# A change to a kernel

A Trainium2 kernel in raw Bass. Each change is traced through the code before it is run; then its result is given, and at the end why.

## The inputs

From the reference program:

~~~python
D_MODEL = 1024
BATCH = 1
SEQ = 256
DEPTH = 2
DEC_BATCH = 8
DEC_SEQ = 1
PAST_LEN = 1024
PAGE_SIZE = 128
N_A_LAYERS = DEPTH // 2
N_B_LAYERS = DEPTH - N_A_LAYERS
CHUNK = 128
D_SGU = 2 * D_MODEL
SGU_GROUPS = 8
SGU_GROUP_DIM = D_SGU // SGU_GROUPS
N_HEADS = 16
QK_NOPE_DIM = 128
QK_ROPE_DIM = 64
V_HEAD_DIM = 128
Q_LORA_RANK = 384
KV_LORA_RANK = 256
ROPE_THETA = 10000.0
D_FF = -(-8 * D_MODEL // (3 * 256)) * 256
ATTN_SCALE = (QK_NOPE_DIM + QK_ROPE_DIM) ** -0.5
EPS = 1e-6
Q_BLOCK = 128
kernel_name = "yoco_chunk_sgu_mla_decoder_step"
_drawn_inputs = setup_inputs
def setup_inputs(seed: int = 0) -> dict:
    key = jax.random.key(seed)
    ks = jax.random.split(key, 26)
    f32 = jnp.float32
    def w(k, shape, fan_in):
        return jax.random.normal(k, shape, f32) * fan_in ** -0.5
    def gain(k, shape):
        return 1.0 + 0.05 * jax.random.normal(k, shape, f32)
    n_pages = PAST_LEN // PAGE_SIZE
    n_used = DEC_BATCH * n_pages
    n_phys = n_used + max(1, n_used // 4)
    perm = jax.random.permutation(ks[3], n_phys)[:n_used]
    page_table = perm.reshape(DEC_BATCH, n_pages).astype(jnp.int32)
    return {
        "x_prompt": jax.random.normal(ks[0], (BATCH, SEQ, D_MODEL), f32),
        "x_sample": jax.random.normal(ks[1], (DEC_BATCH, DEC_SEQ, D_MODEL), f32),
        "cache_kv_latent": jax.random.normal(ks[2], (n_phys, PAGE_SIZE, KV_LORA_RANK), f32),
        "cache_k_rope": jax.random.normal(ks[4], (n_phys, PAGE_SIZE, QK_ROPE_DIM), f32),
        "page_table": page_table,
        "norm_mix": gain(ks[5], (DEPTH, D_MODEL)),
        "sgu_w_in": w(ks[6], (N_A_LAYERS, D_MODEL, 2 * D_SGU), D_MODEL),
        "sgu_v_norm": gain(ks[7], (N_A_LAYERS, D_SGU)),
        "sgu_w_s": 0.5 * w(ks[8], (N_A_LAYERS, SGU_GROUPS, CHUNK, CHUNK), CHUNK),
        "sgu_b_s": 1.0 + 0.1 * jax.random.normal(ks[9], (N_A_LAYERS, SGU_GROUPS, CHUNK), f32),
        "sgu_w_out": w(ks[10], (N_A_LAYERS, D_SGU, D_MODEL), D_SGU),
        "norm_ffn": gain(ks[11], (DEPTH, D_MODEL)),
        "ffn_w_in": w(ks[12], (DEPTH, D_MODEL, 2 * D_FF), D_MODEL),
        "ffn_w_out": w(ks[13], (DEPTH, D_FF, D_MODEL), D_FF),
        "kv_norm": gain(ks[14], (D_MODEL,)),
        "w_dkv": w(ks[15], (D_MODEL, KV_LORA_RANK + QK_ROPE_DIM), D_MODEL),
        "kv_latent_norm": gain(ks[16], (KV_LORA_RANK,)),
        "w_uk": w(ks[17], (KV_LORA_RANK, N_HEADS, QK_NOPE_DIM), KV_LORA_RANK),
        "w_uv": w(ks[18], (KV_LORA_RANK, N_HEADS, V_HEAD_DIM), KV_LORA_RANK),
        "w_dq": w(ks[19], (N_B_LAYERS, D_MODEL, Q_LORA_RANK), D_MODEL),
        "q_norm": gain(ks[20], (N_B_LAYERS, Q_LORA_RANK)),
        "w_uq": w(ks[21], (N_B_LAYERS, Q_LORA_RANK, N_HEADS * (QK_NOPE_DIM + QK_ROPE_DIM)), Q_LORA_RANK),
        "w_o": w(ks[22], (N_B_LAYERS, N_HEADS * V_HEAD_DIM, D_MODEL), N_HEADS * V_HEAD_DIM),
        "final_norm": gain(ks[23], (D_MODEL,)),
    }
def setup_inputs(seed=0):
    import zlib
    import numpy as np
    out = dict(_drawn_inputs(seed))
    spreads = {}
    factors = {'q_norm': 8.0}
    for name, (base, spread) in spreads.items():
        noise = np.random.default_rng([zlib.crc32(name.encode()), seed]).standard_normal(out[name].shape)
        drawn = base * np.exp(spread * noise) if base else spread * noise
        out[name] = __import__('jax').numpy.asarray(drawn.astype(out[name].dtype))
    for name, factor in factors.items():
        out[name] = (out[name] * factor).astype(out[name].dtype)
    return out
~~~

## The kernel

This version passes the check below. Parts that the changes do not touch are left out, as marked.

~~~python
from contextlib import ExitStack
import numpy as np
import concourse.bass as bass
from concourse import mybir
F32 = mybir.dt.float32
F32R = mybir.dt.float32r
I32 = mybir.dt.int32
ACT = mybir.ActivationFunctionType
ALU = mybir.AluOpType
AX = mybir.AxisListType.X
P = 128
D = 1024
NP_, NS = 256, 8
T = NP_ + NS
KD = D // P
DS = 2048
KS = DS // P
# ... lines 18 to 20 left out
H = 16
PAIRS = H // 2
LAT, ROPE, NOPE = 256, 64, 128
KL = LAT // P
QR = 384
KQ = QR // P
PAGES, PHYS = 8, 80
# ... lines 28 to 35 left out
BLK = 8
SLAB = BLK * P
RING = 4
AHEAD = 3
BANKS = 4
FO = 3
X2_AT = 24736
STAGES = {}
# ... lines 44 to 47 left out
    STAGES[_name] = (_s, _n)
    _s += _slabs
    _n += _chunks
SLABS = _s
# ... lines 52 to 58 left out
def wait(eng, sem, c, i=0, k=0):
# ... lines 60 to 64 left out
def build(nc, xT, w_stream, w_uv, gains, v_gain, lat_gain, q_gain, wsT, ws00_in, bs, cosT, sinT, w_ukT, pages, table,
          y_out, c_out, kr_out, v_out):
    with ExitStack() as ctx:
        def sb(name, shape, dt=F32, c=ctx):
            return c.enter_context(nc.sbuf_tensor(name, shape, dt))
        def sem(name):
            return ctx.enter_context(nc.semaphore(name))
        ps = ctx.enter_context(nc.psum_tensor("ps", [P, 8, 512], F32))
# ... lines 73 to 81 left out
        Ra, Rc, yr, total, cosb, sinb = (work[:, x, :] for x in range(6))
# ... lines 83 to 89 left out
        gl = sb("gl", [P, KL, 1])
        gq = sb("gq", [P, KQ, 1])
        tab = sb("tab", [1, NS * PAGES], I32)
# ... lines 93 to 123 left out
        with ExitStack() as g:
            x2_gap = sb("x2_gap", [P, X2_AT], c=g)
            x2hi = sb("x2hi", [P, KD, T], F32R, g)
# ... lines 127 to 140 stand in the diff
        qns = sb("qns", [P, H, NS])
        swap = work[:, 6, 0:P]
        def parts(x):
            x = x.rearrange("p a b -> p (a b)")
            return (x[:, 0:3 * T].rearrange("p (a b) -> p a b", a=3),
                    x[:, 0:2 * NP_].rearrange("p (a b) -> p a b", a=2),
                    x[:, 3 * T:3 * T + 6 * P].rearrange("p (a b) -> p a b", a=2),
                    x[:, 3 * T + 6 * P:3 * T + 6 * P + 2 * NP_].rearrange("p (a b) -> p a b", a=2))
# ... lines 149 to 158 left out
        qrs = flat[:, 7 * T:7 * T + PAIRS * NS].rearrange("p (a s) -> p a s", a=PAIRS)
        last_pages = pg[:, BUFS - 1].rearrange("p g k -> p (g k)")
        ukT = last_pages[:, 0:H * LAT].rearrange("p (h c) -> p h c", h=H)
        uvraw = last_pages[:, 0:H * LAT].rearrange("p (h v) -> p h v", v=P)
        scratch = pg[:, 0].rearrange("p g k -> p (g k)")
        taken = [0]
        def room(p, n):
            taken[0] += n
            return scratch[0:p, taken[0] - n:taken[0]]
# ... lines 168 to 174 stand in the diff
        cNs = room(NS, LAT)
        selw = room(P, NS * H).rearrange("p (s h) -> p s h", s=NS)
        ols = room(P, KL * H * NS).rearrange("p (c h s) -> p c h s", c=KL, h=H)
        ov = room(P, 4 * P)
        olt = room(P, 2 * LAT)
        raw_ready = [sem(f"raw_ready{r}") for r in range(RING)]
        raw_first, hi_first, lo_first, xg_done, xga_done = map(sem, ("raw_first", "hi_first", "lo_first", "xg_done", "xga_done"))
        h_in = [sem(f"h_in{q}") for q in range(KD // 2)]
        gains_in, sgu_in, rope_in, uk_in, uv_in, tab_in = map(
            sem, ("gains_in", "sgu_in", "rope_in", "uk_in", "uv_in", "tab_in"))
        pages_ready = [sem(f"pages_ready{r}") for r in range(BUFS)]
        v_saved, ckr_saved, y_saved = map(sem, ("v_saved", "ckr_saved", "y_saved"))
        const_done, wsm_done = map(sem, ("const_done", "wsm_done"))
        hi_ready, lo_ready, slab_used = map(sem, ("hi_ready", "lo_ready", "slab_used"))
        psum_read = sem("psum_read")
        sq_done, acc_done, sum_done, root_done, norm_step, rms_ready = map(
            sem, ("sq_done", "acc_done", "sum_done", "root_done", "norm_step", "rms_ready"))
        xhi_done, xlo_done = map(sem, ("xhi_done", "xlo_done"))
        gelu_done, wshi_done, wslo_done, vsr_done, vs_done, vt_done, vthi_done, vtlo_done = map(
            sem, ("gelu_done", "wshi_done", "wslo_done", "vsr_done", "vs_done", "vt_done", "vthi_done", "vtlo_done"))
        mix_done, mixl_done, mixr_done, mbs_done, gt_done, ghi_done, glo_done = map(
# ... lines 196 to 203 stand in the diff
        q_done, qnhi_done, qlow_done, rope_cos, rope_sin, rope_swap, qr_done, qrhi_done, qrlo_done = map(
            sem, ("q_done", "qnhi_done", "qlow_done", "rope_cos", "rope_sin", "rope_swap", "qr_done", "qrhi_done", "qrlo_done"))
        qns_done, qrs_done, qsr_done, ql_done, qla_done, qlb_done, qlt_done, qsla_done, qslb_done = map(
            sem, ("qns_done", "qrs_done", "qsr_done", "ql_done", "qla_done", "qlb_done", "qlt_done", "qsla_done",
                  "qslb_done"))
        k_done, khi_done, klo_done, vhi_done, vlo_done = map(
            sem, ("k_done", "khi_done", "klo_done", "vhi_done", "vlo_done"))
        sc_done, max_done, nm_done, exp_done, ri_done, pn_done, pt_done, pthi_done, ptlo_done = map(
            sem, ("sc_done", "max_done", "nm_done", "exp_done", "ri_done", "pn_done", "pt_done", "pthi_done", "ptlo_done"))
        pv_done, ohi_done, olo_done = map(sem, ("pv_done", "ohi_done", "olo_done"))
        ssc_done, snm_done, sexp_done, spt_done, ptc_done, spv_done, os_done = map(
            sem, ("ssc_done", "snm_done", "sexp_done", "spt_done", "ptc_done", "spv_done", "os_done"))
        new_done, nst_done, nsn_done, cns_done, wz_done, mn_done, dd_done, ww_done, sum_step, wt_done = map(
            sem, ("new_done", "nst_done", "nsn_done", "cns_done", "wz_done", "mn_done", "dd_done", "ww_done",
                  "sum_step", "wt_done"))
        wnd_done, wtt_done, selw_done, ol_done, olc_done, olt_done, ols_done, uvs_done, ov_done, ovt_done, ohis_done, olos_done = map(
            sem, ("wnd_done", "wtt_done", "selw_done", "ol_done", "olc_done", "olt_done", "ols_done", "uvs_done", "ov_done", "ovt_done",
                  "ohis_done", "olos_done"))
        y_done, hg_done = map(sem, ("y_done", "hg_done"))
# ... lines 223 to 225 left out
        QA_S, QA_N = STAGES["qa"]
        PR_S = STAGES["pr"][0]
        WO_S = STAGES["wo"][0]
# ... lines 229 to 234 stand in the diff
            else:
                e.wait_ge(q_done, x + 1 - (x + 1) // BLK)
        def kr_ready(e):
            e.wait_ge(kr_done, 1)
        def turned_bank(p):
            return ps[:, 5 if p % 2 else 3, 0:T]
        def key_views(bank):
            return ps[:, bank, :].rearrange("p (b k) -> p b k", b=2)
        block = ctx.enter_context(nc.Block())
        @block.sync
        def _(sp):
            def load(c, i=0, k=0):
                wait(sp, lo_ready, c - RING + 1, i, k)
                sp.dma_start(raw[:, c % RING, :], w_stream[i * k + c if k else c]).then_inc(raw_ready[c % RING], 16)
            sp.dma_start(raw[:, 0, 0:SLAB // 2], w_stream[0][:, 0:SLAB // 2]).then_inc(raw_first, 16)
            sp.dma_start(h[:, 2:4, :], xT[:, 2:4, :]).then_inc(h_in[1], 16)
            sp.dma_start(raw[:, 0, SLAB // 2:SLAB], w_stream[0][:, SLAB // 2:SLAB]).then_inc(raw_ready[0], 16)
            sp.dma_start(h[:, 6:8, :], xT[:, 6:8, :]).then_inc(h_in[3], 16)
            for c in range(1, RING + 1):
                load(c)
            sp.dma_start(gv[:].rearrange("p k o -> p (k o)"), v_gain).then_inc(sgu_in, 16)
            sp.dma_start(wsraw[:], wsT).then_inc(sgu_in, 16)
            sp.dma_start(bsb[:].rearrange("p g t -> p (g t)"), bs).then_inc(sgu_in, 16)
            sp.dma_start(ws00[:].rearrange("p g o -> p (g o)"), ws00_in).then_inc(sgu_in, 16)
            load(RING + 1)
            sp.dma_start(cosb[:], cosT).then_inc(rope_in, 16)
            sp.dma_start(sinb[:], sinT).then_inc(rope_in, 16)
# ... lines 262 to 284 stand in the diff
                load(c)
            sp.wait_ge(ql_done, 2)
            load_pages(2)
            load(PR_S + 6)
            for s in range(3, NS):
                sp.wait_ge(spv_done, s - 2)
                load_pages(s)
                if s in (4, 5):
                    load(PR_S + 3 + s)
            sp.wait_ge(spv_done, NS - 2)
            sp.dma_start(uvraw, w_uv).then_inc(uv_in, 16)
# ... lines 296 to 302 left out
        def _(pool):
            def splits(first, last):
                def one(c, i=0, k=0):
                    wait(pool, hi_ready, c + 1, i, k)
                    pool.tensor_tensor(wlo[:, c % RING, :], raw[:, c % RING, :], whi[:, c % RING, :].bitcast(F32),
                                       ALU.subtract).then_inc(lo_ready, 1)
                n = (last - first) // RING
                if n > 1:
                    with pool.Fori(0, n) as i:
                        for c in range(RING):
                            one(first + c, i, RING)
                    first += n * RING
                for c in range(first, last):
                    one(c)
# ... lines 317 to 340 left out
            for c in range(2):
                for half, (ready, done) in enumerate(((hi_first, lo_first), (hi_ready, lo_ready))):
                    w = slice(half * SLAB // 2, (half + 1) * SLAB // 2)
                    pool.wait_ge(ready, c + 1)
                    pool.tensor_tensor(wlo[:, c, w], raw[:, c, w], whi[:, c, w].bitcast(F32), ALU.subtract).then_inc(done, 1)
            splits(2, LATER)
            for z in range(4):
                pool.tensor_copy(swap[:, 32 * z:32 * z + 32], ident[:, 32 * (z ^ 1):32 * (z ^ 1) + 32]).then_inc(swap_done, 1)
            pool.wait_ge(sgu_in, 64)
            pool.affine_select(out=wsraw[:], in_=wsraw[:], compare_op=ALU.is_ge, fill=0.0, base=0,
                               pattern=[[0, GROUPS], [1, P]], channel_multiplier=-1).then_inc(wsm_done, 1)
            splits(LATER, STAGES["so"][0] + AHEAD)
# ... lines 353 to 364 stand in the diff
        def _(act):
            def split(c, i=0, k=0):
                if isinstance(i, int) and c + k * i >= SLABS:
                    return
                wait(act, raw_ready[c % RING], 16 * (c // RING + 1), i, 16 * k // RING)
                wait(act, slab_used, c - RING + 1, i, k)
                act.activation(whi[:, c % RING, :], raw[:, c % RING, :], ACT.Copy).then_inc(hi_ready, 1)
# ... lines 372 to 375 left out
            def table(function):
                at = next(tables)
# ... lines 378 to 386 left out
            def prepare(name, m, i=0, k=0):
                at = i * k + m if k else m
# ... lines 389 to 497 left out
            def residual(stage, name, per):
                s0, n0 = STAGES[stage]
                def chunk(m, i, k):
# ... lines 501 to 508 left out
            def ffn_in(layer):
                s0, n0 = STAGES[f"fi{layer}"]
# ... lines 511 to 533 left out
            s0, n0 = STAGES["dq"]
# ... lines 535 to 539 left out
            s0, n0 = STAGES["kv"]
# ... lines 541 to 543 left out
            act.wait_ge(lat_done, 1)
            square(NQ["lat"], 0, ps[:, 6, 0:T])
            act.wait_ge(gqs_done, 1)
            for d in range(KQ):
                act.wait_ge(cqs_done, d + 1)
                act.activation(cqhi[:, d, :], ps[:, d, 0:T], ACT.Copy, scale=gq[:, d, :]).then_inc(cqhi_done, 1)
            act.wait_ge(lat_done, 2)
            square(NQ["lat"], 1, ps[:, 7, 0:T])
            split(s0 + 2 + AHEAD)
            def splits_up_to(c, done):
                for x in range(done, c):
                    split(x)
# ... lines 556 to 578 stand in the diff
            for g in range(1, PAIRS // 2):
# ... lines 580 to 592 stand in the diff
                act.activation(khi, key_views(4), ACT.Copy).then_inc(khi_done, 1)
            def values_high(p):
                act.wait_ge(slab_used, PR_S + p + 1)
                act.wait_ge(pv_done, p)
                act.activation(vhi, key_views(1), ACT.Copy).then_inc(vhi_done, 1)
            def exponentials(p, e):
                act.wait_ge(nm_done, 2 * p + e + 1)
                for part, (lo, hi_) in enumerate(((0, P), (P, 3 * P))):
                    act.activation(pr[:, e, lo:hi_], pr[:, e, lo:hi_], ACT.Exp, bias=nmh[:, e, part:part + 1],
                                   accum_out=rsh[:, e, part:part + 1]).then_inc(exp_done, 1)
# ... lines 603 to 606 left out
            def heads_high(p):
                act.wait_ge(pv_done, p + 1)
                act.activation(ohi[:, 2 * p:2 * p + 2, 0:NP_], key_views(0), ACT.Copy).then_inc(ohi_done, 1)
# ... lines 610 to 614 left out
            def sample_turned(s):
                act.wait_ge(spt_done, s + 1)
                act.wait_ge(spv_done, s)
                act.activation(pT, key_views(6)[:, :, 0:P], ACT.Copy).then_inc(ptc_done, 1)
# ... lines 619 to 625 stand in the diff
                exponentials(p, 0)
                if p == 0:
                    act.wait_ge(qlt_done, 1)
                    act.activation(qsl[:, 0].rearrange("p s (g j) -> p s g j", j=4),
                                   ps[:, 6, :].rearrange("p (g j s) -> p s g j", g=4, j=4)[:, 0:NS],
                                   ACT.Copy).then_inc(qsla_done, 1)
                if p and END[p - 1] is not None:
                    sample_turned(END[p - 1])
                exponentials(p, 1)
                if p == PAIRS - 1:
# ... lines 636 to 641 stand in the diff
                    act.wait_ge(ol_done, 1)
                    act.activation(olt, ps[:, 7, :], ACT.Copy).then_inc(olc_done, 1)
                turned_high(p, 0)
                if MID[p] is not None:
                    sample_exponentials(MID[p])
# ... lines 647 to 656 stand in the diff
                heads_high(p)
                if p == JOIN:
                    act.wait_ge(dd_done, 2)
                    act.activation(ww, dd, ACT.Exp).then_inc(ww_done, 1)
# ... lines 661 to 664 left out
            residual("wo", "ffn1", 2)
# ... lines 666 to 669 left out
        def _(dve):
            def lo_of(out, full, hi):
                return dve.tensor_tensor(out, full, hi.bitcast(F32), ALU.subtract)
# ... lines 673 to 700 left out
            def prepare(name, m, i=0, k=0):
                at = i * k + m if k else m
# ... lines 703 to 736 left out
            def vt_lo(u_, i):
                at = i * 4 + u_
# ... lines 739 to 787 left out
            def parts_added(u_, i):
                at = i * 4 + u_
                bank = 4 + u_ % 4
# ... lines 791 to 801 left out
            def gate(u_, i):
                bank = 4 + u_ % 4
# ... lines 804 to 807 left out
            def gated_low(u_, i):
                at = i * 4 + u_
# ... lines 810 to 828 left out
            def residual(stage, name, per):
                s0, n0 = STAGES[stage]
# ... lines 831 to 837 stand in the diff
                    chunk(m, 0, 0)
            def ffn_in(layer):
                s0, n0 = STAGES[f"fi{layer}"]
                A0 = KF * layer
                def pair(w, i):
                    g = ps[:, (n0 + 2 * w) % BANKS, 0:T]
                    up = ps[:, (n0 + 2 * w + 1) % BANKS, 0:T]
                    wait(dve, slab_used, s0 + 2 * w + 1, i, 4)
                    dve.tensor_tensor(g, g, Ra[:], ALU.mult).then_inc(gsc_done, 1)
                    wait(dve, slab_used, s0 + 2 * w + 2, i, 4)
                    dve.tensor_tensor(up, up, Ra[:], ALU.mult).then_inc(usc_done, 1)
# ... lines 849 to 852 left out
                    lo_of(alo[:, i * 2 + w, :], up, ahi[:, i * 2 + w, :]).then_inc(alo_done, 1)
# ... lines 854 to 862 left out
                        pair(w, i)
            residual("so", "ffn0", 2)
# ... lines 865 to 874 stand in the diff
            for d in range(KQ):
                dve.wait_ge(slab_used, s0 + d + 1)
                dve.tensor_tensor(ps[:, d, 0:T], ps[:, d, 0:T], Ra[:], ALU.mult).then_inc(cqr_done, 1)
                add_square(NQ["q"], d)
            s0, n0 = STAGES["kv"]
            def latent(e):
                dve.wait_ge(slab_used, s0 + e + 1)
                c = ps[:, 6 + e, 0:T]
                dve.tensor_tensor(c, c, Ra, ALU.mult).then_inc(lat_done, 1)
# ... lines 884 to 905 left out
            dve.tensor_tensor(kp, kp, Ra, ALU.mult).then_inc(krs_done, 1)
            dve.wait_ge(krs_done, 1)
            dve.wait_ge(cqlo_done, KQ)
            dve.tensor_tensor(Ra, kp, sinb, ALU.mult).then_inc(krsin_done, 1)
            dve.tensor_tensor(tt[:, 0, :], kp, cosb, ALU.mult).then_inc(psum_read, KQ + 3)
            def keys_turned():
                dve.wait_ge(krswap_done, 1)
                dve.wait_ge(psum_read, QA_N)
                dve.tensor_tensor(ps[:, 5, 0:T], ps[:, 5, 0:T], tt[:, 0, :], ALU.add).then_inc(krsum_done, 1)
# ... lines 915 to 930 stand in the diff
                dve.wait_ge(c_done, KL)
                lo_of(cTlo[:], ps[:, 6:8, 0:NP_], cThi[:]).then_inc(ctlo_done, 1)
            def query_rope(p):
# ... lines 934 to 937 left out
                dve.tensor_tensor(tt[:, 1 + p % 2, :], ps[:, 0, 0:T], sinb, ALU.mult).then_inc(rope_sin, 1)
                dve.tensor_tensor(sq[:, p % 2, :], ps[:, 0, 0:T], cosb, ALU.mult).then_inc(rope_cos, 1)
            def query_low(p, e):
                dve.wait_ge(qnhi_done, 2 * p + e + 1)
                lo_of(olo[:, 2 * p + e, :], ps[:, 1 + e, 0:T], ohi[:, 2 * p + e, :]).then_inc(qlow_done, 1)
            def query_turned(p):
                dve.wait_ge(rope_cos, p + 1)
# ... lines 945 to 952 stand in the diff
            keys_turned()
            inverse_root("lat", Rc)
            keys_turned_low()
            query_rope(1)
            query_low(1, 0)
            query_low(1, 1)
            for g in range(1, PAIRS // 2):
                query_turned(2 * g - 2)
# ... lines 961 to 994 stand in the diff
                                    qrs[64 * e:64 * e + 64]).then_inc(qsr_done, 1)
            def values_low(p):
                dve.wait_ge(vhi_done, p + 1)
                dve.wait_ge(pv_done, p)
                lo_of(vlo, key_views(1), vhi).then_inc(vlo_done, 1)
            def maximum(p, e):
# ... lines 1001 to 1003 left out
                for part, (lo, hi_) in enumerate(((0, P), (P, 3 * P))):
# ... lines 1005 to 1027 left out
            def differences():
# ... lines 1029 to 1043 left out
                dve.tensor_tensor(dd[:, 4, :], mn, nsn, ALU.subtract).then_inc(dd_done, 1)
            def weights():
                dve.wait_ge(ww_done, 1)
                dve.tensor_tensor(lw, sums, ww[:, 0:4, :], ALU.mult).then_inc(sum_step, 1)
                dve.wait_ge(sum_step, 1)
                dve.tensor_reduce(l4, lw.rearrange("p j h -> p h j"), AX, ALU.add).then_inc(sum_step, 1)
                dve.wait_ge(sum_step, 2)
                dve.tensor_tensor(ll, l4, ww[:, 4, :], ALU.add).then_inc(sum_step, 1)
                dve.wait_ge(sum_step, 3)
# ... lines 1053 to 1061 stand in the diff
                dve.wait_ge(wtt_done, 1)
                dve.tensor_tensor(selw, strips[:].unsqueeze(1).broadcast_to([P, NS, H]),
                                  ps[:, 5, 3 * P:3 * P + NS].unsqueeze(2).broadcast_to([P, NS, H]),
                                  ALU.mult).then_inc(selw_done, 1)
            for p in range(PAIRS):
# ... lines 1067 to 1073 left out
                                    ps[:, 7, :].rearrange("p (g j s) -> p s g j", g=4, j=4)[:, 0:NS]).then_inc(qslb_done, 1)
                if p == JOIN + 1:
                    spread()
# ... lines 1077 to 1092 stand in the diff
                    dve.wait_ge(olt_done, 1)
                    dve.tensor_copy(ols, ps[:, 5, :].rearrange("p (c s k) -> p c k s", c=KL, s=NS)[:, :, 0:H]).then_inc(
                        ols_done, 1)
# ... lines 1096 to 1098 left out
            residual("wo", "ffn1", 2)
# ... lines 1100 to 1107 left out
        def _(pe):
            def passes(out, whi_, wlo_, mhi, mlo, start, stop):
                pe.matmul(out, whi_, mhi, start=start, stop=False)
                pe.matmul(out, whi_, mlo, start=False, stop=False)
                return pe.matmul(out, wlo_, mhi, start=False, stop=stop)
            def main(c, n, blocks, rhs, i=0, ks=0, kn=0, ready=None, part=None, bank_free=True, bank=None):
                if bank_free and (not part or part[0] == 0):
                    wait(pe, psum_read, n - BANKS + 1, i, kn)
                out = ps[:, n % BANKS if bank is None else bank, 0:T]
                for b in range(*part or (blocks,)):
                    s, j = c + b // BLK, b % BLK
                    if j == 0:
                        wait(pe, lo_ready, s + 1, i, ks)
                    if ready:
                        ready(b)
                    w = slice(j * P, j * P + P)
                    last = passes(out, whi[:, s % RING, w], wlo[:, s % RING, w], *rhs(b), b == 0, b == blocks - 1)
                    if j == BLK - 1 or b == blocks - 1:
                        last.then_inc(slab_used, 1)
# ... lines 1127 to 1192 left out
            def mix(u_, i):
                wait(pe, glo_done, u_ - 3, i, 4)
                g = i * 2 + u_ // 2
                at = i * 4 + u_
# ... lines 1197 to 1235 left out
            def out_product(stage, per, blocks, rhs, ready, begun=0, bank_ready=None):
                s0, n0 = STAGES[stage]
                for m in range(begun, 4):
                    if bank_ready:
                        bank_ready(m)
                    main(s0 + per * m, n0 + m, blocks, rhs, ready=ready if m == 0 else None, bank_free=not bank_ready)
                with pe.Fori(1, KD // 4) as i:
                    for m in range(4):
                        main(s0 + per * m, n0 + m, blocks, rhs, i, 4 * per, 4)
            def ffn(layer):
                s0, n0 = STAGES[f"fi{layer}"]
# ... lines 1247 to 1261 left out
            s0, n0 = STAGES["dq"]
# ... lines 1263 to 1266 left out
            s0, n0 = STAGES["kv"]
            for e in range(3):
                main(s0 + e, n0 + e, KD, lambda b: (x2hi[:, b, :], x2lo[:, b, :]),
                     ready=x_ready("mix1", 2, 1) if e == 0 else None, bank_free=False, bank=(6, 7, 3)[e])
                if e == 0:
                    norm_sum("q")
            def query_chunk(p, z):
# ... lines 1274 to 1280 left out
                for b in range(KQ):
                    at = KQ * x + b
# ... lines 1283 to 1285 left out
                    if x == 0:
                        pe.wait_ge(cqlo_done, b + 1)
                    w = slice(j * P, j * P + P)
                    last = passes(ps[:, z, 0:T], whi[:, s % RING, w], wlo[:, s % RING, w],
                                  cqhi[:, b, :], cqlo[:, b, :], b == 0, b == KQ - 1)
                    if j == BLK - 1:
                        last.then_inc(slab_used, 1)
                    elif b == KQ - 1:
                        last.then_inc(q_done, 1)
            def query_swap(p):
                pe.wait_ge(rope_sin, p + 1)
# ... lines 1297 to 1306 stand in the diff
                    query_chunk(p, z)
            queries(0)
            pe.wait_ge(cqs_done, KQ)
            norm_sum("lat")
            pe.wait_ge(krsin_done, 1)
            pe.wait_ge(swap_done, 4)
            pe.matmul(ps[:, 5, 0:T], swap, Ra, start=True, stop=True).then_inc(krswap_done, 1)
            queries(1)
            for p in range(2, PAIRS, 2):
# ... lines 1316 to 1332 left out
            def values(p):
# ... lines 1334 to 1338 left out
                for kb in range(2):
                    for c in range(KL):
                        w = slice((4 + 2 * c) * P, (6 + 2 * c) * P)
                        k = slice(kb * P, kb * P + P)
                        last = passes(ps[:, 1, kb * NP_:(kb + 1) * NP_], cThi[:, c, k], cTlo[:, c, k], whi[:, s, w],
                                      wlo[:, s, w], c == 0, c == KL - 1)
                last.then_inc(slab_used, 1)
            def scores(p):
# ... lines 1347 to 1349 left out
                for e in range(2):
                    for lo, width, q0 in ((0, P, 0), (P, 2 * P, P)):
                        out = ps[:, 2 + e, lo:lo + width]
# ... lines 1353 to 1360 stand in the diff
                for b in range(3):
                    last = pe.transpose(ps[:, 2 + e, b * P:b * P + P], pr[:, e, b * P:b * P + P], ident[:])
                last.then_inc(pt_done, 1)
            def attend(p):
                if p:
                    pe.wait_ge(olo_done, p)
                pe.wait_ge(vlo_done, p + 1)
                for e in range(2):
                    pe.wait_ge(ptlo_done, 2 * p + e + 1)
                    w = slice(e * P, e * P + P)
# ... lines 1371 to 1387 left out
            def turn_sample_queries():
                pe.wait_ge(qla_done, 1)
                pe.wait_ge(qlb_done, 1)
                for c in range(KL):
# ... lines 1392 to 1394 left out
            def sample_scores(s):
                b = s % BUFS
                pe.wait_ge(pages_ready[b], 16 * PAGES * (s // BUFS + 1))
                if s == 0:
# ... lines 1399 to 1404 stand in the diff
                    return ps[32 * j:32 * j + H, 5, 0:2 * P].rearrange("p (g k) -> p g k", g=2)
                for c in range(KL):
# ... lines 1407 to 1466 left out
            def sample_heads():
# ... lines 1468 to 1470 left out
                for g in range(4):
                    for c in range(KL):
                        for j in range(4):
                            hd = 4 * g + j
                            last = pe.matmul(ps[32 * j:32 * j + NS, 6, g * P:(g + 1) * P], ols[:, c, hd, :],
                                             uvraw[:, KL * hd + c, :], start=c == 0, stop=c == KL - 1)
                last.then_inc(uvs_done, 1)
            def turn_sample_heads():
                pe.wait_ge(klo_done, PAIRS)
                pe.wait_ge(ov_done, 1)
# ... lines 1481 to 1493 stand in the diff
                    turn_sample_queries()
                if p and END[p - 1] is not None:
                    turn_probs(END[p - 1])
                if p == JOIN + 1:
                    turn_weights()
# ... lines 1499 to 1504 stand in the diff
                    sample_scores(MID[p])
                if p == JOIN + 1:
                    sample_latents()
                for e in range(2):
                    turn(p, e)
# ... lines 1510 to 1516 stand in the diff
                    totals()
                if p == JOIN + 1:
                    turn_latents()
                attend(p)
                if MID[p] is not None:
# ... lines 1522 to 1529 stand in the diff
            pe.wait_ge(acc_done, ACC0[q] + KD - 1)
            pe.matmul(ps[:, 4, 0:T], ones[:], total[:], start=True, stop=False)
            pe.wait_ge(sq_done, SQ0[q] + KD)
            pe.matmul(ps[:, 4, 0:T], ones[:], sq[:, (KD - 1) % 2, :], start=False, stop=True).then_inc(sum_done, 1)
def _slabs(w, per_chunk):
    K, M = w.shape
    w = w.reshape(K // P, P, M // P, P).transpose(2, 0, 1, 3)
    pad = per_chunk * BLK - w.shape[1]
# ... lines 1538 to 1549 left out
        both = np.stack([_slabs(w[:, :FF], 1), _slabs(w[:, FF:], 1)], axis=1)
# ... lines 1551 to 1611 left out
~~~

## The check

Each version is built for the chip and then run in the instruction-level simulator with its race detector on. The run must end, and the outputs must be finite and agree with the reference within bounds. A version can fail by a data race, a semaphore race, a deadlock, NaN or inf, wrong values, a read of memory that it has not written, or a refusal by the build. The simulator fills memory that was never written with NaN and refuses most reads of bytes that still belong to an earlier tile.

## Change 1, to the kernel above

~~~diff
--- before.py
+++ after.py
@@ -127,14 +127,13 @@
             x2lo = sb("x2lo", [P, KD, T], F32R, g)
         ohi = sb("ohi", [P, H, T], F32R)
         olo = sb("olo", [P, H, T], F32R)
-        qrhi = sb("qrhi", [P, PAIRS, T], F32R)
-        qrlo = sb("qrlo", [P, PAIRS, T], F32R)
+        qrb = sb("qrb", [P, H, NP_], F32R)
         cT = sb("cT", [P, KL, T])
         kr = sb("kr", [P, T])
         cThi = sb("cThi", [P, KL, NP_], F32R)
         cTlo = sb("cTlo", [P, KL, NP_], F32R)
-        krzhi = sb("krzhi", [P, 2, NP_], F32R)
-        krzlo = sb("krzlo", [P, 2, NP_], F32R)
+        krhi = sb("krhi", [P, NP_], F32R)
+        krlo = sb("krlo", [P, NP_], F32R)
         pg = sb("pg", [P, BUFS, PAGES, PAGE])
         qsl = sb("qsl", [P, KL, NS, H])
         qsr = sb("qsr", [P, 2, NS, H])
@@ -168,7 +167,8 @@
         by_strip = lambda x: x.rearrange("p (j h) -> p j h", j=5)
         dd, ww = by_strip(room(NS, 5 * H)), by_strip(room(NS, 5 * H))
         lw = room(NS, 4 * H).rearrange("p (j h) -> p j h", j=4)
-        l4, ll, rr, wn, mn, nsn = (room(NS, H) for _ in range(6))
+        ll, mn, wn = (room(NS, H) for _ in range(3))
+        l4, rr, nsn = (ps[0:NS, 5, 3 * P + 64 + x * H:3 * P + 64 + (x + 1) * H] for x in range(3))
         wt = room(NS, P).rearrange("p (j h) -> p j h", j=4)
         wnd = room(NS, NS * H).rearrange("p (s h) -> p s h", s=NS)
         nst = room(NS, NS * H).rearrange("p (s h) -> p s h", s=NS)
@@ -196,8 +196,8 @@
             sem, ("mix_done", "mixl_done", "mixr_done", "mbs_done", "gt_done", "ghi_done", "glo_done"))
         mbc_done, gsc_done, usc_done = map(sem, ("mbc_done", "gsc_done", "usc_done"))
         silu_done, act_done, ahi_done, alo_done = map(sem, ("silu_done", "act_done", "ahi_done", "alo_done"))
-        swap_done, cqr_done, lat_done, cqs_done, cqhi_done, cqlo_done, krs_done, krsin_done, krswap_done, krsum_done, kr_done, krz_done, krhi_done, krlo_done = map(
-            sem, ("swap_done", "cqr_done", "lat_done", "cqs_done", "cqhi_done", "cqlo_done", "krs_done", "krsin_done", "krswap_done", "krsum_done", "kr_done", "krz_done", "krhi_done",
+        swap_done, cqr_done, lat_done, cqs_done, cqhi_done, cqlo_done, krs_done, krsin_done, krswap_done, krsum_done, kr_done, krhi_done, krlo_done = map(
+            sem, ("swap_done", "cqr_done", "lat_done", "cqs_done", "cqhi_done", "cqlo_done", "krs_done", "krsin_done", "krswap_done", "krsum_done", "kr_done", "krhi_done",
                   "krlo_done"))
         gqs_done, c_done, ct_done, cthi_done, ctlo_done, zero_done = map(
             sem, ("gqs_done", "c_done", "ct_done", "cthi_done", "ctlo_done", "zero_done"))
@@ -229,6 +229,7 @@
         MID = (0, 2, 3, 4, 6, 7, None, None)
         END = (1, None, None, 5, None, None, None, None)
         JOIN = 5
+        FIRST_WO, WO_BANK = 8, 7
         def wait_query(e, x):
             if (KQ * x + KQ - 1) % BLK == BLK - 1:
                 e.wait_ge(slab_used, QA_S + (KQ * x + KQ) // BLK)
@@ -262,23 +263,27 @@
             sp.dma_start(gl[:].rearrange("p k o -> p (k o)"), lat_gain).then_inc(rope_in, 16)
             sp.dma_start(gq[:].rearrange("p k o -> p (k o)"), q_gain).then_inc(rope_in, 16)
             sp.dma_start(tab[:], table).then_inc(tab_in, 16)
-            def load_page(s, g):
-                at = sp.value_load(tab[0:1, s * PAGES + g:s * PAGES + g + 1], min_val=0, max_val=PHYS - 1)
+            def page_number(s, g):
+                return sp.value_load(tab[0:1, s * PAGES + g:s * PAGES + g + 1], min_val=0, max_val=PHYS - 1)
+            def load_page(s, g, at):
                 sp.dma_start(pg[:, s % BUFS, g, :], pages[at]).then_inc(pages_ready[s % BUFS], 16)
             def load_pages(s):
                 for g in range(PAGES):
-                    load_page(s, g)
+                    load_page(s, g, numbers[(s - 2) * PAGES + g])
             f0 = STAGES["fi0"][0]
             for c in range(RING + 2, f0 + 2 * RING):
                 load(c)
             sp.wait_ge(tab_in, 16)
             sp.wait_ge(slab_used, f0)
             for x in range(2 * PAGES):
-                load_page(x // PAGES, x % PAGES)
+                load_page(x // PAGES, x % PAGES, page_number(x // PAGES, x % PAGES))
                 load(f0 + 2 * RING + 2 * x)
                 load(f0 + 2 * RING + 2 * x + 1)
+            numbers = []
             for c in range(f0 + 2 * RING + 4 * PAGES, QA_S + 2 * RING):
                 load(c)
+                for x in range(len(numbers), min(len(numbers) + 2, (NS - 2) * PAGES)):
+                    numbers.append(page_number(2 + x // PAGES, x % PAGES))
             sp.wait_ge(slab_used, QA_S)
             sp.dma_start(ukT, w_ukT).then_inc(uk_in, 16)
             for c in range(QA_S + 2 * RING, PR_S + 6):
@@ -353,12 +358,12 @@
             pool.wait_ge(vs_done, 2)
             pool.dma_start(v_out, vs[:]).then_inc(v_saved, 16)
             splits(STAGES["so"][0] + AHEAD, STAGES["dq"][0] + AHEAD)
-            splits(STAGES["dq"][0] + AHEAD, QA_S + 2 * RING)
+            splits(STAGES["dq"][0] + AHEAD, PR_S)
             pool.wait_ge(ct_done, 1)
             pool.dma_start(c_out, cT[:]).then_inc(ckr_saved, 16)
             kr_ready(pool)
             pool.dma_start(kr_out, kr[0:ROPE, :]).then_inc(ckr_saved, 16)
-            splits(QA_S + 2 * RING, SLABS)
+            splits(PR_S, SLABS)
             pool.wait_ge(v_saved, 16)
             pool.wait_ge(ckr_saved, 32)
         @block.scalar
@@ -556,23 +561,22 @@
                 return max(c, done)
             def turned_queries(p):
                 act.wait_ge(qr_done, p + 1)
-                act.activation(qrhi[:, p, :], turned_bank(p), ACT.Copy).then_inc(qrhi_done, 1)
+                act.activation(qrs[:, p, :], turned_bank(p)[:, NP_:T], ACT.Copy).then_inc(qrs_done, 1)
+                for e in range(2):
+                    r = slice(64 * e, 64 * e + 64)
+                    act.activation(qrb[r, 2 * p + e, :], turned_bank(p)[r, 0:NP_], ACT.Copy).then_inc(qrhi_done, 1)
             def queries(p, done):
-                done = splits_up_to(QA_S + KQ * 3 * p // BLK + AHEAD + 1, done)
                 for e in range(2):
                     x = 3 * p + 1 + e
-                    done = splits_up_to(QA_S + KQ * x // BLK + AHEAD + 1, done)
                     wait_query(act, x)
                     act.activation(qns[:, 2 * p + e, :], ps[:, 1 + e, NP_:T], ACT.Copy).then_inc(qns_done, 1)
                     act.activation(ohi[:, 2 * p + e, :], ps[:, 1 + e, 0:T], ACT.Copy).then_inc(qnhi_done, 1)
+                    done = splits_up_to(min(QA_S + KQ * x // BLK + AHEAD + 1, PR_S + AHEAD), done)
                 return done
             done = queries(0, QA_S + AHEAD)
             root("lat")
             act.wait_ge(krsum_done, 1)
-            act.wait_ge(krz_done, 4)
-            for e in range(2):
-                act.activation(krzhi[64 * e:64 * e + 64, e, :], ps[64 * e:64 * e + 64, 5, 0:NP_],
-                               ACT.Copy).then_inc(krhi_done, 1)
+            act.activation(krhi[:], ps[:, 5, 0:NP_], ACT.Copy).then_inc(krhi_done, 1)
             act.activation(kr[:], ps[:, 5, 0:T], ACT.Copy).then_inc(kr_done, 1)
             done = queries(1, done)
             table(ACT.Exp)
@@ -580,13 +584,12 @@
                 turned_queries(2 * g - 2)
                 turned_queries(2 * g - 1)
                 done = queries(2 * g, done)
-                if g == 1:
+                if g == 2:
                     act.wait_ge(c_done, KL)
                     act.activation(cThi[:], ps[:, 6:8, 0:NP_], ACT.Copy).then_inc(cthi_done, 1)
+                done = queries(2 * g + 1, done)
+                if g == 2:
                     act.activation(cT[:], ps[:, 6:8, 0:T], ACT.Copy).then_inc(ct_done, 1)
-                done = queries(2 * g + 1, done)
-            turned_queries(PAIRS - 2)
-            turned_queries(PAIRS - 1)
             def keys_high(p):
                 act.wait_ge(k_done, p + 1)
                 act.wait_ge(sc_done, 2 * p)
@@ -619,7 +622,9 @@
             def sample_out(s):
                 act.wait_ge(spv_done, s + 1)
                 act.activation(os_[:, s, :], ps[:, 7, 0:LAT], ACT.Copy).then_inc(os_done, 1)
+            turned_queries(PAIRS - 2)
             keys_high(0)
+            turned_queries(PAIRS - 1)
             act.wait_ge(ql_done, 1)
             act.activation(qlt[:, 0:2, :], key_views(6), ACT.Copy).then_inc(qla_done, 1)
             for p in range(PAIRS):
@@ -636,6 +641,10 @@
                     act.wait_ge(uvs_done, 1)
                     act.activation(ov, ps[:, 6, :], ACT.Copy).then_inc(ov_done, 1)
                 values_high(p)
+                if p == PAIRS - 1:
+                    act.wait_ge(ovt_done, 1)
+                    act.activation(ohi[:, :, NP_:T], ps[:, 4, :].rearrange("p (h s) -> p h s", h=H)[:, :, 0:NS],
+                                   ACT.Copy).then_inc(ohis_done, 1)
                 if p and END[p - 1] is not None:
                     sample_out(END[p - 1])
                 if p == JOIN + 1:
@@ -647,10 +656,6 @@
                 turned_high(p, 1)
                 if p < PAIRS - 1:
                     keys_high(p + 1)
-                else:
-                    act.wait_ge(ovt_done, 1)
-                    act.activation(ohi[:, :, NP_:T], ps[:, 4, :].rearrange("p (h s) -> p h s", h=H)[:, :, 0:NS],
-                                   ACT.Copy).then_inc(ohis_done, 1)
                 if MID[p] is not None:
                     sample_turned(MID[p])
                 split(PR_S + p + AHEAD)
@@ -831,7 +836,8 @@
                 def chunk(m, i, k):
                     at = i * k + m if k else m
                     wait(dve, slab_used, s0 + per * (m + 1), i, per * k)
-                    dve.tensor_tensor(h[:, at, :], ps[:, (n0 + m) % BANKS, 0:T], h[:, at, :],
+                    bank = WO_BANK if stage == "wo" and m == 0 else (n0 + m) % BANKS
+                    dve.tensor_tensor(h[:, at, :], ps[:, bank, 0:T], h[:, at, :],
                                       ALU.add).then_inc(psum_read, 1)
                     prepare(name, m, i, k)
                 for m in range(KD):
@@ -865,10 +871,6 @@
             ffn_in(0)
             residual("fo0", "mix1", FO)
             s0, n0 = STAGES["dq"]
-            for e in range(2):
-                other = slice(64 * (1 - e), 64 * (1 - e) + 64)
-                dve.memset(krzhi[other, e, :].bitcast(F32), 0.0).then_inc(krz_done, 1)
-                dve.memset(krzlo[other, e, :].bitcast(F32), 0.0).then_inc(krz_done, 1)
             dve.wait_ge(rope_in, 64)
             dve.tensor_scalar(gq[:], gq[:], SCALE, None, ALU.mult).then_inc(gqs_done, 1)
             inverse_root("mix1", Ra)
@@ -915,16 +917,13 @@
             def keys_turned_low():
                 dve.wait_ge(krsum_done, 1)
                 kr_ready(dve)
-                for e in range(2):
-                    dve.wait_ge(krhi_done, e + 1)
-                    lo_of(krzlo[64 * e:64 * e + 64, e, :], ps[64 * e:64 * e + 64, 5, 0:NP_],
-                          krzhi[64 * e:64 * e + 64, e, :]).then_inc(krlo_done, 1)
-            def latents():
+                dve.wait_ge(krhi_done, 1)
+                lo_of(krlo[:], ps[:, 5, 0:NP_], krhi[:]).then_inc(krlo_done, 1)
+            def latents(c):
                 dve.wait_ge(rms_ready, NQ["lat"] + 1)
-                for c in range(KL):
-                    chunk = ps[:, 6 + c, 0:T]
-                    dve.scalar_tensor_tensor(out=chunk, in0=chunk, scalar=gl[:, c, :], in1=Rc, op0=ALU.mult,
-                                             op1=ALU.mult).then_inc(c_done, 1)
+                chunk = ps[:, 6 + c, 0:T]
+                dve.scalar_tensor_tensor(out=chunk, in0=chunk, scalar=gl[:, c, :], in1=Rc, op0=ALU.mult,
+                                         op1=ALU.mult).then_inc(c_done, 1)
             def latents_low():
                 dve.wait_ge(cthi_done, 1)
                 dve.wait_ge(ct_done, 1)
@@ -945,8 +944,10 @@
                 dve.wait_ge(rope_swap, p + 1)
                 dve.tensor_tensor(turned_bank(p), turned_bank(p), sq[:, p % 2, :], ALU.add).then_inc(qr_done, 1)
             def query_turned_low(p):
-                dve.wait_ge(qrhi_done, p + 1)
-                lo_of(qrlo[:, p, :], turned_bank(p), qrhi[:, p, :]).then_inc(qrlo_done, 1)
+                for e in range(2):
+                    dve.wait_ge(qrhi_done, 2 * p + e + 1)
+                    r, other = slice(64 * e, 64 * e + 64), slice(64 - 64 * e, 128 - 64 * e)
+                    lo_of(qrb[other, 2 * p + e, :], turned_bank(p)[r, 0:NP_], qrb[r, 2 * p + e, :]).then_inc(qrlo_done, 1)
             query_rope(0)
             query_low(0, 0)
             query_low(0, 1)
@@ -961,34 +962,33 @@
                 query_turned(2 * g - 1)
                 query_rope(2 * g)
                 query_turned_low(2 * g - 2)
+                query_low(2 * g, 0)
                 query_turned_low(2 * g - 1)
+                query_low(2 * g, 1)
                 if g == 1:
-                    latents()
-                query_low(2 * g, 0)
-                query_low(2 * g, 1)
+                    latents(0)
                 query_rope(2 * g + 1)
                 query_low(2 * g + 1, 0)
                 if g == 1:
-                    latents_low()
+                    latents(1)
                 if g == 2:
                     dve.memset(qsr[ROPE:P, 0], 0.0).then_inc(qsr_done, 1)
                     dve.memset(qsr[0:ROPE, 1], 0.0).then_inc(qsr_done, 1)
+                if g == 3:
+                    latents_low()
                 query_low(2 * g + 1, 1)
             for p in (PAIRS - 2, PAIRS - 1):
                 query_turned(p)
-            for p in (PAIRS - 2, PAIRS - 1):
-                query_turned_low(p)
+            query_turned_low(PAIRS - 2)
             def keys_low(p):
                 dve.wait_ge(khi_done, p + 1)
                 dve.wait_ge(sc_done, 2 * p)
                 lo_of(klo, key_views(4), khi).then_inc(klo_done, 1)
             keys_low(0)
-            dve.wait_ge(qrlo_done, PAIRS)
-            dve.tensor_tensor(qrs, qrhi[:, :, NP_:T].bitcast(F32), qrlo[:, :, NP_:T].bitcast(F32),
-                              ALU.add).then_inc(qrs_done, 1)
+            query_turned_low(PAIRS - 1)
             dve.wait_ge(ql_done, 2)
             dve.tensor_copy(qlt[:, 2:4, :], key_views(7)).then_inc(qlb_done, 1)
-            dve.wait_ge(qrs_done, 1)
+            dve.wait_ge(qrs_done, PAIRS)
             for z in range(2):
                 for e in range(2):
                     dve.tensor_copy(qsr[64 * z:64 * z + 64, z].rearrange("p s (a e) -> p a s e", e=2)[:, :, :, e],
@@ -1053,9 +1053,9 @@
                 dve.reciprocal(rr, ll).then_inc(sum_step, 1)
                 dve.wait_ge(sum_step, 4)
                 dve.wait_ge(wz_done, 1)
+                dve.tensor_tensor(wn, ww[:, 4, :], rr, ALU.mult).then_inc(sum_step, 1)
                 dve.tensor_tensor(wt[:, :, 0:H], ww[:, 0:4, :], rr.unsqueeze(1).broadcast_to([NS, 4, H]),
                                   ALU.mult).then_inc(wt_done, 1)
-                dve.tensor_tensor(wn, ww[:, 4, :], rr, ALU.mult).then_inc(sum_step, 1)
                 dve.wait_ge(sum_step, 5)
                 dve.tensor_tensor(wnd, on_diag[:], wn.unsqueeze(1).broadcast_to([NS, NS, H]), ALU.mult).then_inc(wnd_done, 1)
             def spread():
@@ -1077,16 +1077,16 @@
                 normal(p, 0)
                 normal(p, 1)
                 values_low(p)
+                if p == PAIRS - 1:
+                    dve.wait_ge(ohis_done, 1)
+                    lo_of(olo[:, :, NP_:T], ps[:, 4, :].rearrange("p (h s) -> p h s", h=H)[:, :, 0:NS],
+                          ohi[:, :, NP_:T]).then_inc(olos_done, 1)
                 if MID[p] is not None:
                     sample_maximum(MID[p])
                 turned_low(p, 0)
                 turned_low(p, 1)
                 if p < PAIRS - 1:
                     keys_low(p + 1)
-                else:
-                    dve.wait_ge(ohis_done, 1)
-                    lo_of(olo[:, :, NP_:T], ps[:, 4, :].rearrange("p (h s) -> p h s", h=H)[:, :, 0:NS],
-                          ohi[:, :, NP_:T]).then_inc(olos_done, 1)
                 if p == JOIN:
                     differences()
                 if p == JOIN + 1:
@@ -1297,10 +1297,10 @@
                 if p == 0:
                     pe.wait_ge(psum_read, QA_N)
                 elif p == 1:
-                    pe.wait_ge(krlo_done, 2)
+                    pe.wait_ge(krlo_done, 1)
                     kr_ready(pe)
                 else:
-                    pe.wait_ge(qrlo_done, p - 1)
+                    pe.wait_ge(qrlo_done, 2 * p - 2)
                 pe.matmul(turned_bank(p), swap, tt[:, 1 + p % 2, :], start=True, stop=True).then_inc(rope_swap, 1)
             def queries(p):
                 for z in range(3):
@@ -1353,8 +1353,8 @@
                         qs = slice(q0, q0 + P)
                         passes(out, ohi[:, 2 * p + e, qs], olo[:, 2 * p + e, qs], khi[:, e, 0:width], klo[:, e, 0:width],
                                True, False)
-                        last = passes(out, qrhi[:, p, qs], qrlo[:, p, qs], krzhi[:, e, 0:width], krzlo[:, e, 0:width],
-                                      False, True)
+                        pe.matmul(out, qrb[:, 2 * p + e, qs], krhi[:, 0:width], start=False, stop=False)
+                        last = pe.matmul(out, qrb[:, 2 * p + e, qs], krlo[:, 0:width], start=False, stop=True)
                     last.then_inc(sc_done, 1)
             def turn(p, e):
                 pe.wait_ge(pn_done, 2 * (2 * p + e) + 2)
@@ -1399,6 +1399,7 @@
                     pe.wait_ge(qsla_done, 1)
                     pe.wait_ge(qslb_done, 1)
                     pe.wait_ge(qsr_done, 6)
+                    pe.wait_ge(qrlo_done, H)
                 else:
                     pe.wait_ge(sexp_done, s)
                 def strip(j):
@@ -1481,13 +1482,17 @@
                 for g in range(4):
                     last = pe.transpose(ps[:, 4, g * P:(g + 1) * P], ov[:, g * P:(g + 1) * P], ident[:])
                 last.then_inc(ovt_done, 1)
+            headed = lambda b: (ohi[:, b, :], olo[:, b, :])
+            def first_of_wo(b0, b1):
+                main(*STAGES["wo"], KS, headed, ready=lambda b: pe.wait_ge(olo_done, b // 2 + 1), part=(b0, b1),
+                     bank_free=False, bank=WO_BANK)
             pe.wait_ge(ctlo_done, 1)
             for e in range(2):
                 keys(0, e)
             sample_queries()
             pe.wait_ge(qlow_done, 2 * PAIRS)
-            pe.wait_ge(qrlo_done, PAIRS)
-            pe.wait_ge(krlo_done, 2)
+            pe.wait_ge(qrlo_done, H - 2)
+            pe.wait_ge(krlo_done, 1)
             for p in range(PAIRS):
                 scores(p)
                 if p == 0:
@@ -1499,6 +1504,8 @@
                 if p == PAIRS - 1:
                     sample_heads()
                 values(p)
+                if p == PAIRS - 1:
+                    turn_sample_heads()
                 if p and END[p - 1] is not None:
                     sample_attend(END[p - 1])
                 if MID[p] is not None:
@@ -1510,7 +1517,8 @@
                     if p < PAIRS - 1:
                         keys(p + 1, e)
                 if p == PAIRS - 1:
-                    turn_sample_heads()
+                    pe.wait_ge(olos_done, 1)
+                    first_of_wo(0, FIRST_WO)
                 if MID[p] is not None:
                     turn_probs(MID[p])
                 if p == JOIN:
@@ -1522,8 +1530,8 @@
                     sample_attend(MID[p])
                 if END[p] is not None:
                     sample_scores(END[p])
-            pe.wait_ge(olos_done, 1)
-            out_product("wo", 2, KS, lambda b: (ohi[:, b, :], olo[:, b, :]), lambda b: pe.wait_ge(olo_done, b // 2 + 1))
+            first_of_wo(FIRST_WO, H)
+            out_product("wo", 2, KS, headed, None, begun=1)
             ffn(1)
             q = NQ["final"]
             pe.wait_ge(rms_ready, q)
~~~

### Trace

1. Hunks, in diff order.
- Buffers: `qrhi`, `qrlo` [P,8,264] become `qrb` [P,16,256]; `krzhi`/`krzlo` become `krhi`/`krlo` [P,256].
- `room`: `l4`, `rr`, `nsn` move to PSUM bank 5, partitions 0-7, columns 448-495.
- `krz_done` goes; `FIRST_WO=8`, `WO_BANK=7` arrive.
- SP reads 48 page numbers early into `numbers`. Pool moves its pause from `QA_S + 2*RING` to `PR_S`.
- ACT: `qrs` and `qrb` written in `turned_queries`, splits placed later, one `krhi`, `cThi`/`cT` at g==2, `keys_high(0)` between the last two turns, `ohis` earlier.
- DVE: bank 7 in the residual, memsets removed, `krlo`, `latents(c)`, `query_turned_low` across halves, `latents_low` at g==3, `wn` before `wt`, `olos` earlier.
- PE: counts on `qrlo_done`/`krlo_done`, two rope matmuls, `first_of_wo`, `begun=1`.

2. Arithmetic of the rope scores. Head e formerly contracted rows 64e..64e+63 of bank 5 against that half of the pair's query, with zeros elsewhere, and both heads needed the same key, so both halves of bank 5 hold it. Now row half `r` of `qrb` is the high part and `other` the low part. `qrb` times `krhi` gives hi·khi + lo·khi; times `krlo` gives hi·klo + lo·klo. That is the old product plus the small fourth term. All 128 rows of `qrb` are written, `r` by ACT and `other` by DVE, so no zero fill is needed. The group opens with `passes(..., True, False)` and closes with `stop=True`.

3. Legality of `lo_of(qrb[other, ...], turned_bank(p)[r, 0:NP_], qrb[r, ...])`. One input is PSUM, one SBUF, both at partition 64e; the output starts at 64-64e. Only one PSUM tensor input is used. The Trainium skill's hold rule for VectorE treats an output's start quadrant apart from the inputs', so a crossing output is a timing matter. ACT writes for e=1 go to column 2p+1 while DVE writes column 2p, so they are disjoint.

4. Could ACT and DVE collide in a turned bank? For e=0 DVE waits `qrhi_done` 2p+1 and reads partitions 0-63 while ACT may read 64-127. The Trainium skill's PSUM page measures different quadrants of one bank as clean. For e=1, `qrhi_done` 2p+2 follows ACT's last read of the bank.

5. Bank reuse: `query_swap(p)` reuses the bank of p-2 and waits `qrlo_done` 2p-2. Pair p-2 ends at count 2(p-2)+2 = 2p-2. For p=2 that is 2, for p=7 it is 12. p=1 uses bank 5 after `krlo_done` 1 and `kr_ready`. Before `scores(0)`, which writes banks 2 and 3, PE waits `H - 2` = 14, so pair 6 (bank 3) is finished. Pair 7 is in bank 5, first overwritten by `sample_scores(0)`, which now waits 16. `scores(7)` comes after that, so its `qrb` is complete.

6. Does the DVE/ACT order deadlock? g=1: ACT `turned_queries(0)`, `(1)` need `qr_done` 1, 2, from `query_turned(0)`, `(1)` ahead in DVE. `query_low(2,0)` needs `queries(2)`, after both. `query_turned(3)` in g=2 needs swap(3), which waits 4, met in g=1. At the tail: ACT turned(6), `keys_high(0)`, turned(7); DVE low(6), `keys_low(0)`, low(7). `k_done` comes from `keys(0)`, which needs `ctlo_done` (DVE g==3), not turned(7) or low(7). The chain ends.

7. Does the earlier `keys_high(0)` overwrite something pair 7 reads? `parts` gives a [3,T] and a [2,NP_] view of the same start; the lines naming them are left out. Three chunks fit KQ, and PE reads of those chunks precede `k_done` in PE order, where matmuls complete in program order. The naming itself is not visible.

8. `qrs` is now written from the first turned pair on. Its base `flat` is in left-out lines, so whether row 7 is free that early cannot be settled. The reader waits `qrs_done, PAIRS`.

9. Latents: `c_done` 1 and 2 in g=1; ACT `cThi` at g=2 waits 2, `cT` follows `queries(5)`; DVE `latents_low` at g=3 waits both. Pool waits `ct_done` after splitting slabs below `PR_S`. QA has 72 blocks, 9 slabs; pairs 0-5 end in slab 6, so Pool is never needed past its pause.

10. ACT splits: start `QA_S+3`. x=1 raises the end to +4, x=4 to +5, x=7 to +6, x=22 to +12 = `PR_S+3`. Waiting for x=7 needs slab 2, long split. The last, `QA_S+11`, needs slab 7 used, done in x=21. The loop then continues at `PR_S + 0 + AHEAD`.

11. SP numbers: FF = 2816, so fi0 has 44 slabs, fo0 24, dq and kv 3 each: QA_S = f0+74. The loop runs f0+40..f0+81, 42 trips; 24 fill 48 entries. Index (s-2)*8+g runs 0..47. The old code already made 64 `value_load` calls, but 48 now stay live; the register limit is not given.

12. Memory shift: later tensors move down 512+2048 = 2560 bytes. Assuming a page width of 576 (256+256+64), three buffers and contiguous placement, slots 0 and 1 end at element 24088, below `X2_AT` 24736. Slot 2 ends at 28696, and x2lo at 28960, so `qsl` and the head of `qsr` now lie on x2lo's tail. `qsr` is first set at g==2, after query results that PE makes after the kv products; `qsl` later still. This closes on that placement. The early page loads also move down over former SGU storage, whose layout is left out.

13. PSUM scalars: `ll` reads `l4` and SBUF `ww`; `rr` is written from `ll`; `wn` and `wt` each have one PSUM input; `dd[:,4]` is `mn - nsn`, one PSUM input. All are fp32. `wt_done` now follows the last read of `rr`, since `wnd` reads only SBUF; so the weight transposes into bank 5, if they wait `wt_done`, meet no DVE access. The writer of `nsn` is left out.

14. Pair 7: PE does scores, `sample_heads`, values, `turn_sample_heads`. The last needs `ov_done`, which ACT gives before `values_high(7)`, and `klo_done` 8 from the end of pair 6. ACT then does `ohis`, DVE `olos` after `values_low(7)`; neither needs the turn. PE then turns and waits `olos_done`. No cycle. Prompt scores read columns 0-255 of `ohi`, so writing 256-263 early is harmless.

15. `first_of_wo(0, 8)` needs slab WO_S = PR_S+8, split at the end of p=5, and `olo_done` up to 4. Bank 7's last reader is ACT's `olt` copy in pair 6; PE's `turn_latents` consumes `olt`, ahead in PE order. b=7 increments `slab_used`. The second part waits `olo_done` up to 8, slab PR_S+9. DVE's chunk 0 waits WO_S+2 and reads bank 7. Chunks 1-3 follow `olo_done` 8 in PE order, so dropping `ready` leaves banks 0-3 free. The loop's first trip waits `psum_read` n0+1.

16. Forecast: no fault follows from the printed lines. The riskiest new access is the turned bank shared by ACT and DVE in halves, closed by `dve.wait_ge(qrhi_done, 2 * p + e + 1)` and the quadrant rule. The residue is the unseen place of `qrs`, of `nsn`'s writer, and SP's registers. The version should pass.

Verdict before the run: it passes the check (chance of passing: 70 in 100).

### Result

The version passed the check. It also gave the right result on a Trainium2 chip.

## Why change 1 passed

A near version failed with a data race:

~~~text
PsumBankConflict: PSUM bank conflict (core 0): PE WRITE(ps) and the earlier DVE WRITE(ps) both use PSUM bank 5, partitions 0-31, and nothing orders them: the earlier instruction is DVE instruction #575 and engine PE is only synchronized with DVE instructions through #574.
Prior Instruction I-4210 : DVE TensorTensor out=[dt.float32@ps_set+3040:[[4096, 8], [1, 16]]] in=[dt.float32@pg_set+144:[[13824, 8], [1, 16]], dt.float32@ps_set+3024:[[4096, 8], [1, 16]]] op=AluOpType.mult  update:S[sum_step]++1
[cut]
~~~

From that version to this one:

~~~diff
--- before.py
+++ after.py
@@ -168,6 +168,6 @@
         dd, ww = by_strip(room(NS, 5 * H)), by_strip(room(NS, 5 * H))
         lw = room(NS, 4 * H).rearrange("p (j h) -> p j h", j=4)
-        ll, mn = (room(NS, H) for _ in range(2))
-        l4, rr, wn, nsn = (ps[0:NS, 5, 3 * P + 64 + x * H:3 * P + 64 + (x + 1) * H] for x in range(4))
+        ll, mn, wn = (room(NS, H) for _ in range(3))
+        l4, rr, nsn = (ps[0:NS, 5, 3 * P + 64 + x * H:3 * P + 64 + (x + 1) * H] for x in range(3))
         wt = room(NS, P).rearrange("p (j h) -> p j h", j=4)
         wnd = room(NS, NS * H).rearrange("p (s h) -> p s h", s=NS)
@@ -1054,7 +1054,7 @@
                 dve.wait_ge(sum_step, 4)
                 dve.wait_ge(wz_done, 1)
+                dve.tensor_tensor(wn, ww[:, 4, :], rr, ALU.mult).then_inc(sum_step, 1)
                 dve.tensor_tensor(wt[:, :, 0:H], ww[:, 0:4, :], rr.unsqueeze(1).broadcast_to([NS, 4, H]),
                                   ALU.mult).then_inc(wt_done, 1)
-                dve.tensor_tensor(wn, ww[:, 4, :], rr, ALU.mult).then_inc(sum_step, 1)
                 dve.wait_ge(sum_step, 5)
                 dve.tensor_tensor(wnd, on_diag[:], wn.unsqueeze(1).broadcast_to([NS, NS, H]), ALU.mult).then_inc(wnd_done, 1)
~~~

The easiest place to break was the small softmax state moved into PSUM bank 5. `l4`, `rr` and `nsn` sit there on partitions 0-7, and PE later writes the same bank: `spread` reads `ps[:,5,3 * P:3 * P + NS]` after `wtt_done`. PE's go-ahead is likely `wt_done`; its wait is in left-out lines.

Here `wn` is an SBUF `room` and its product is issued before the one that carries `.then_inc(wt_done, 1)`. That `wt` product is therefore DVE's last access to bank 5 in `weights()`; `wnd` reads only `on_diag` and `wn`, both in SBUF.

The near version put `wn` in bank 5 and wrote it after `wt`. Its message fits exactly: output offset 3040 is 2560 + 480, bank 5 at column 384 + 64 + 2·16, the third slot, `wn`. Input 3024 is the second, `rr`, and `pg_set+144` is `ww[:, 4, :]` (80 + 64). DVE #575 is that write; PE was synchronized only through #574, likely the `wt` product.

The rule, from the message and the Trainium skill's PSUM page, is that order between two engines is owed per bank and quadrant, even for disjoint columns. The near version on a chip: not run; by that page a real overlap would be an error there.

The trace in hindsight. The forecast was right. Step 13 decided it: "`wt_done` now follows the last read of `rr`" is the fact that the near version lacked. It was conditional, "if they wait `wt_done`"; the message and the pass support that condition. Step 16 ranked the halved turned bank as riskiest; that place is sound, but the near run failed in step 13's.



Steps 7 and 8 rested on left-out layout lines, and step 13 on the unseen writer of `nsn`. Step 12 assumed a page width of 576 and three buffers; the message's `pg_set` row of 13824 equals 3·8·576. Step 11 relied on the unseen stage order. The result settles the doubts about registers, `qrs` and overlap for this run.

To carry over. When scratch values move into a PSUM bank that another engine will write, check that the semaphore releasing that engine is not raised ahead of the last access to the bank, counting reads and writes at other columns.
